# A change to a kernel

A Trainium2 kernel in raw Bass. Each change is traced through the code before it is run; then its result is given, and at the end why.

## The inputs

From the reference program:

~~~python
D_MODEL = 1024
BATCH = 1
SEQ = 512
DEPTH = 2
M_HEADS = 4
M_DH = D_MODEL // M_HEADS
M_W = M_HEADS * M_DH
M_CHUNK = 128
CONV_W = 4
POOL_WINDOWS = (2, 4, 8, 16)
POOL_GROUPS = 4
POOL_W = D_MODEL
POOL_G = POOL_W // POOL_GROUPS
A_HEADS = 8
A_DK = 64
A_DV = 2 * A_DK
A_QK_W = A_HEADS * 2 * A_DK
A_V_W = A_HEADS * A_DV
Q_BLOCK = 128
ROPE_THETA = 10000.0
N_BRANCH = 3
FF = -(-8 * D_MODEL // (3 * 256)) * 256
NORM_EPS = 1e-6
NEG_BIG = -1e30
SPLIT_SIZES = (M_W, M_W, M_W, M_W, M_HEADS, M_HEADS, POOL_W, A_QK_W, A_QK_W, A_V_W, N_BRANCH * D_MODEL)
N_IN = sum(SPLIT_SIZES)
kernel_name = "hybrid_mlstm_pool_diffattn_block"
_drawn_inputs = setup_inputs
def setup_inputs(seed: int = 0) -> dict:
    key = jax.random.key(seed)
    ks = jax.random.split(key, 18)
    f32 = jnp.float32
    def nrm(k, shape, scale):
        return jax.random.normal(k, shape, f32) * scale
    x = nrm(ks[0], (BATCH, SEQ, D_MODEL), 1.0)
    g_mix = 1.0 + nrm(ks[1], (DEPTH, D_MODEL), 0.02)
    w_in = nrm(ks[2], (DEPTH, D_MODEL, N_IN), D_MODEL ** -0.5)
    b_i = nrm(ks[3], (DEPTH, M_HEADS), 0.1)
    b_f = jnp.linspace(3.0, 6.0, M_HEADS, dtype=f32)[None, :] + nrm(ks[4], (DEPTH, M_HEADS), 0.1)
    b_if = jnp.concatenate([b_i, b_f], axis=-1)
    conv_qk = nrm(ks[5], (DEPTH, CONV_W, 2 * M_W), CONV_W ** -0.5)
    w_m_out = nrm(ks[6], (DEPTH, M_W, D_MODEL), M_W ** -0.5)
    w_pool = nrm(ks[7], (DEPTH, POOL_GROUPS, POOL_G, POOL_G), POOL_G ** -0.5)
    pool_scale = 1.0 + nrm(ks[8], (DEPTH, POOL_W), 0.02)
    g_qk = 1.0 + nrm(ks[9], (DEPTH, 2, A_DK), 0.02)
    lam_p = nrm(ks[10], (DEPTH, 4, A_DK), 0.1)
    g_diff_head = 1.0 + nrm(ks[11], (DEPTH, A_DV), 0.02)
    w_diff_out = nrm(ks[12], (DEPTH, A_V_W, D_MODEL), A_V_W ** -0.5)
    w_out = nrm(ks[13], (DEPTH, D_MODEL, D_MODEL), D_MODEL ** -0.5)
    g_ffn = 1.0 + nrm(ks[14], (DEPTH, D_MODEL), 0.02)
    w_gate_up = nrm(ks[15], (DEPTH, D_MODEL, 2 * FF), D_MODEL ** -0.5)
    w_down = nrm(ks[16], (DEPTH, FF, D_MODEL), FF ** -0.5)
    return {"x": x, "g_mix": g_mix, "w_in": w_in, "b_if": b_if, "conv_qk": conv_qk,
            "w_m_out": w_m_out, "w_pool": w_pool, "pool_scale": pool_scale, "g_qk": g_qk,
            "lam_p": lam_p, "g_diff_head": g_diff_head, "w_diff_out": w_diff_out, "w_out": w_out,
            "g_ffn": g_ffn, "w_gate_up": w_gate_up, "w_down": w_down}
def setup_inputs(seed=0):
    import zlib
    import numpy as np
    out = dict(_drawn_inputs(seed))
    spreads = {}
    factors = {'pool_scale': 4.774, 'g_qk': 3.693, 'g_diff_head': 5.014, 'g_ffn': 3.064}
    for name, (base, spread) in spreads.items():
        noise = np.random.default_rng([zlib.crc32(name.encode()), seed]).standard_normal(out[name].shape)
        drawn = base * np.exp(spread * noise) if base else spread * noise
        out[name] = __import__('jax').numpy.asarray(drawn.astype(out[name].dtype))
    for name, factor in factors.items():
        out[name] = (out[name] * factor).astype(out[name].dtype)
    return out
~~~

## The kernel

This version passes the check below. Parts that the changes do not touch are left out, as marked.

~~~python
import concourse.bass as bass
from concourse import mybir
from concourse.alu_op_type import AluOpType as ALU
F32 = mybir.dt.float32
F32R = mybir.dt.float32r
ACT = mybir.ActivationFunctionType
AX = mybir.AxisListType
P = 128
D = 1024
S = 512
DEPTH = 2
KT = D // P
NB = S // P
FF = 2816
FT = FF // P
UC = 256
MH, MDH = 4, 256
AH, DK = 8, 64
EPS = 1e-6
NEG_BIG = -1e30
C_MQ, C_MK, C_MV, C_IF, C_PU = 0, D, 2 * D, 4 * D, 4 * D + 2 * MH
# ... lines 22 to 29 stand in the diff
for _n, _u, _v in SECTIONS:
    UBASE[_n], VBASE[_n] = UPL, VPL
    UPL, VPL = UPL + _u, VPL + _v
DOWN_K = ((0, 8), (8, 8), (16, 6))
R_GMIX, R_GFFN, R_PSC, R_CONV, R_GDH = 0, KT, 2 * KT, 3 * KT, 3 * KT + 64
NROWS = R_GDH + 1
K_ID, K_MASK, K_BIG, K_ONE, K_HOT, K_CNT, K_LAM, K_COS = 0, 128, 256, 384, 512, 516, 532, 536
# ... lines 37 to 41 left out
def build_trunk(nc, x, g_mix, w_in, b_if, conv_qk, w_m_out, w_pool, pool_scale, g_qk, lam_p, g_diff_head,
                w_diff_out, w_out, g_ffn, w_gate_up, w_down, consts, out):
    base = (nc.sbuf_base + 31) // 32 * 32
    KB = 1024
    def at(name, offset, shape, dt=F32):
        return nc.alloc_sbuf_tensor_at(name, shape, dt, offset=base + offset)
    h_hi = at("h_hi", 0, [P, KT, S], F32R)
    h_lo = at("h_lo", 16 * KB, [P, KT, S], F32R)
    raw = [at(f"raw{s}", (32 + 8 * s) * KB, [P, KT, UC]) for s in range(2)]
    w_hi = [at(f"w_hi{s}", (48 + 8 * s) * KB, [P, KT, UC], F32R) for s in range(2)]
    w_lo = [at(f"w_lo{s}", (64 + 8 * s) * KB, [P, KT, UC], F32R) for s in range(2)]
    Z1, Z2, Z3, Z4, ZT = 80 * KB, 112 * KB, 144 * KB, 160 * KB, 176 * KB
    qkn = at("qkn", Z1, [P, AH, 2, NB, P])
    o_sp = at("o_sp", Z1, [P, AH, 2, S], F32R)
# ... lines 56 to 62 stand in the diff
    gate = at("gate", Z3, [P, KT, S])
    mg = at("mg", Z4, [P, KT, S])
    act_hi = at("act_hi", Z1, [P, FT, S], F32R)
    act_lo = at("act_lo", Z1 + 44 * KB, [P, FT, S], F32R)
    xt = at("xt", ZT, [P, KT, S])
    glu = at("glu", ZT + 16 * KB, [P, 2, S])
# ... lines 69 to 80 left out
    osq = at("osq", ZT + 17 * KB, [P, NB, P])
    mc = at("mc", Z1, [P, 4, S])
    mvh = at("mvh", Z1 + 8 * KB, [P, NB, MDH])
    moh = at("moh", Z1 + 12 * KB, [P, NB, MDH])
    decay = at("decay", Z1 + 16 * KB, [P, 10 * P])
    hn = at("hn", Z1 + 21 * KB, [P, NB, MDH])
# ... lines 87 to 97 stand in the diff
    row_t = at("row_t", Z3 + 12 * KB, [P, S])
    row_u = at("row_u", Z3 + 14 * KB, [P, S])
    row_a = at("row_a", ZT + 16 * KB, [P, 10 * P])
    off = ZT + 22 * KB
# ... lines 102 to 113 left out
    kc, pcol, rb, ac, emt, ifn, lamt, bif, st, st_s, mx2, mp = (
# ... lines 115 to 121 left out
    lamp = at("lamp", Z4 + 14 * KB, [P, 2, DK])
    ident = kc[:, K_ID:K_ID + P]
    causal = kc[:, K_MASK:K_MASK + P]
    big = kc[:, K_BIG:K_BIG + P]
    ones = kc[:, K_ONE:K_ONE + P]
# ... lines 127 to 140 stand in the diff
    START_AT_1 = ("o_norm", "s_exp", "a_t", "o_lo", "m_decay", "m_num", "m_lo", "act_lo_done")
    bank_free = [sem["bank_free0"], sem["bank_free1"]]
    def unit(l, name, j):
        return l * UPL + (UBASE[name] + j)
    def tile(l, name, j):
        return l * VPL + (VBASE[name] + j)
    def wait_alone(eng, s, value):
        eng.wait_ge(s, value)
        eng.sem_inc(sem["waits_over"], 1)
    def tile_wait(eng, l, name, j, t):
        if t == 1:
            eng.wait_ge(sem["units_done"], unit(l, name, j) + 3)
        else:
            eng.wait_ge(sem["tile0_done"], tile(l, name, j // 3 if name == "dn" else j) + 1)
# ... lines 155 to 161 stand in the diff
        @block.sync
        def _(sp):
            sp.dma_start(kc[:, :], consts).then_inc(sem["const_loaded"], 16)
            sp.dma_start(xnat[:, :, :], x[0].rearrange("(b p) d -> p b d", p=P)).then_inc(sem["x_loaded"], 16)
            def load(l, name, j, s, src, kn=KT):
                need = sp.snap(unit(l, name, j) + 1)
                sp.wait_ge(sem["split_done"], need)
                sp.dma_start(raw[s][:, 0:kn, :], src).then_inc(raw_ready[s], 16)
            def columns(w, l, col, rows=D):
                return w[bass.ds(l, 1), :, bass.ds(col, UC)].rearrange("o (k p) n -> p (o k) n", p=P)
            def section(l, name, w, col, n):
                with sp.Fori(0, n // 2) as i:
                    for s in range(2):
                        load(l, name, 2 * i + s, s, columns(w, l, i * (2 * UC) + (col + s * UC)))
            with sp.Fori(0, DEPTH) as l:
# ... lines 177 to 187 stand in the diff
                section(l, "gm", w_in, C_GM, 4)
                section(l, "wm", w_m_out, 0, 4)
                section(l, "wo", w_out, 0, 4)
                with sp.Fori(0, FF // UC) as i:
                    for s in range(2):
                        load(l, "gu", 2 * i + s, s, columns(w_gate_up, l, i * UC + s * FF))
                with sp.Fori(0, 2) as i:
                    for j in range(6):
                        k0, kn = DOWN_K[j % 3]
                        src = w_down[bass.ds(l, 1), k0 * P:(k0 + kn) * P, bass.ds(i * (2 * UC) + (j // 3) * UC, UC)]
# ... lines 198 to 203 left out
        def _(pool):
# ... lines 205 to 207 left out
            pool.drain()
# ... lines 209 to 211 left out
            def square_sums(norm):
                for k in range(KT):
# ... lines 214 to 216 left out
                    else:
                        pool.drain()
# ... lines 219 to 223 left out
            for lay in range(DEPTH):
                one = slice(lay, lay + 1)
                for row, rows, src in ((R_GMIX, KT, g_mix[one].rearrange("o (t p) -> (o t) p", p=P)),
# ... lines 227 to 230 left out
                    pool.dma_start(prow[row:row + rows, lay, :], src).then_inc(sem["prow_loaded"], 16)
            square_sums(0)
            with pool.Fori(0, DEPTH) as l:
# ... lines 234 to 236 left out
                pool.dma_start(gqk[:, :, :], g_qk[one].rearrange("o a d -> o (a d)").to_broadcast([P, 2 * DK]).rearrange("p (a d) -> p a d", a=2)).then_inc(sem["small_loaded"], 16)
                pool.dma_start(lams[:, :, :], lam_p[one].rearrange("o a d -> o (a d)").to_broadcast([P, 4 * DK]).rearrange("p (a d) -> p a d", a=4)).then_inc(sem["small_loaded"], 16)
                with nc.allow_non_contiguous_dma(reason="eight columns of w_in"):
                    pool.dma_start(wif, w_in[one, :, C_IF:C_IF + 2 * MH].rearrange("o (k p) n -> p (o k) n", p=P)).then_inc(sem["if_loaded"], 16)
                norm_rstd(2 * l)
                wait_alone(pool, sem["xt_tile"], stream_tile(2 * l, KT))
# ... lines 243 to 274 stand in the diff
                pool.dma_start(xt[:, :, :].rearrange("p k s -> p (k s)"), xt_dram).then_inc(sem["xt_back"], 16)
                with pool.Fori(1, MH) as h:
                    wait_alone(pool, sem["m_hn"], l * MH + h)
                    vo_head(h)
# ... lines 279 to 282 left out
        def _(act):
            def copy(dst, src, scale=1.0):
                return nc.scalar.activation(dst, src, ACT.Identity, scale=scale)
            def split_hi(l, name, j, s, kn=KT):
                u = unit(l, name, j)
                act.wait_ge(sem["units_done"], u + 1)
                act.wait_ge(raw_ready[s], (u - s) * 8 + 16)
                copy(w_hi[s][:, 0:kn, :], raw[s][:, 0:kn, :]).then_inc(sem["hi_ready"], 1)
            def dense(l, name, i, evac, hooks=(None,) * 5, kn=KT, last_kn=KT, last=False, wait_tile=True):
                hooks = dict(enumerate(hooks))
                split_hi(l, name, 2 * i + 1, 1, kn)
                for s in range(2):
                    if s == 1 and not last:
                        split_hi(l, name, 2 * i + 2, 0, last_kn)
                    for t in range(2):
                        if hooks.get(2 * s + t):
                            hooks[2 * s + t]()
                        if evac:
                            if wait_tile:
                                tile_wait(act, l, name, 2 * i + s, t)
                            evac(s, t)
                if hooks.get(4):
                    hooks[4]()
            def stream_hi(norm, k, kk, gcol):
# ... lines 307 to 309 left out
                nc.scalar.activation(h_hi[:, bass.ds(k, 1), :].rearrange("p o s -> p (o s)"), tile_k, ACT.Identity,
                                     scale=pcol[:, bass.ds(gcol + k, 1)]).then_inc(sem["hhi_done"], 1)
# ... lines 312 to 340 left out
            def attn_ohi(l, h):
                act.wait_ge(sem["o_t"], l * AH + h + 1)
                nc.scalar.activation(o_sp[:, bass.ds(h, 1), 0, :].rearrange("p o s -> p (o s)"), B[5][:, :], ACT.Identity,
                                     scale=lamt[:, 4:5]).then_inc(sem["o_hi"], 1)
            def blocks(dst, t):
                for b in range(2):
                    n = 2 * t + b
                    ins = nc.scalar.activation(dst(n), bank[t][:, b * UC:(b + 1) * UC], ACT.Identity, scale=st[:, 44 + n:45 + n])
                ins.then_inc(bank_free[t], 1)
                act.drain().then_inc(sem["aev"], 1)
            def evac_qk(l, i, qk):
                def evac(s, t):
                    n = l * 16 + 8 * qk + 4 * i + 2 * s + t
                    wait_alone(act, sem["q_red"], n + 1)
                    for b in range(2):
                        ins = nc.scalar.activation(qsq[:, t, b * UC:(b + 1) * UC], bank[t][:, b * UC:(b + 1) * UC], ACT.Square,
                                                   scale=st[:, 44 + 2 * t + b:45 + 2 * t + b])
                    ins.then_inc(sem["q_sq"], 1)
                    blocks(lambda b: qkn[:, bass.ds(i * 4 + 2 * s, 2), qk, b, :], t)
                return evac
            def evac_nat(i, dst):
# ... lines 362 to 367 stand in the diff
                        attn_probs(l, h - 1, (0, 1, 2, 3))
                def before1():
                    if tail:
                        attn_osq(l, h - 1)
                def before2():
                    attn_qk(l, h)
                def before3():
                    attn_exp(l, h, (0, 1))
                def after():
                    if tail:
                        attn_ohi(l, h - 1)
                    attn_exp(l, h, (2, 3))
                dense(l, name, i, evac, (before0, before1, before2, before3, after))
            for k in range(KT):
                stream_hi(0, k, k, R_GMIX)
            def layer_head(l):
# ... lines 384 to 386 left out
                copy(wif_hi[:, :, :], wif).then_inc(sem["if_hi"], 1)
            with act.Fori(0, DEPTH) as l:
                split_hi(l, "aq", 0, 0)
                dense(l, "aq", 0, evac_qk(l, 0, 0), (lambda: act.wait_ge(sem["rstd_done"], 2 * l + 1), None, None, None, None))
                layer_head(l)
                dense(l, "aq", 1, evac_qk(l, 1, 0))
                with act.Fori(0, 2) as i:
                    dense(l, "ak", i, evac_qk(l, i, 1))
# ... lines 395 to 405 stand in the diff
                    attn_probs(l, AH - 1, (0, 1, 2, 3))
                def tail1():
                    attn_osq(l, AH - 1)
                def tail3():
                    attn_ohi(l, AH - 1)
                def rows_log():
# ... lines 412 to 415 left out
                    act.drain()
                    nc.scalar.activation(row_u[0:MH, :], row_t[0:MH, :], ACT.Exp, scale=-1.0)
                    act.drain()
                    nc.scalar.activation(row_t[0:MH, :], row_u[0:MH, :], ACT.Ln, bias=1.0).then_inc(sem["row_log"], 1)
                def rows_emt():
# ... lines 421 to 441 stand in the diff
                        act.wait_ge(sem["gate_out"], (2 * l + which) * KT + n + 1)
                        g = gate[:, bass.ds(n, 1), :].rearrange("p o s -> p (o s)")
                        nc.scalar.activation(g, g, ACT.Tanh, scale=0.5).then_inc(sem["gate_done"], 1)
                    return tanh
                with act.Fori(0, 2) as i:
                    dense(l, "ga", i, gate_tanh(0, i), wait_tile=False)
                with act.Fori(0, 2) as i:
                    dense(l, "wd", i, None)
                def m_front_decay(h):
                    hd = l * MH + h + 1
                    act.wait_ge(sem["m_diag"], hd)
                    act.wait_ge(sem["m_num"], l * MH + h + 1)
                    for jc in range(NB):
                        for sc in range(jc + 1):
                            src = mdiag[:, jc, :] if sc == jc else B[3][:, jc * P:(jc + 1) * P]
# ... lines 457 to 459 left out
                    ins.then_inc(sem["m_decay"], 1)
                def m_front_tanh(h):
                    for k in range(4):
                        act.wait_ge(sem["m_conv"], (l * MH + h) * 4 + k + 1)
                        if k:
                            act.wait_ge(sem["m_c"], (l * MH + h) * 4 + k)
                        nc.scalar.activation(mth[:, :], mc[:, k, :], ACT.Tanh, scale=0.5).then_inc(sem["m_th"], 1)
                def m_tail_tanh(h):
                    act.wait_ge(sem["m_vo"], (l * MH + h + 1) * 32)
                    nc.scalar.activation(moh[:, :, :], moh[:, :, :], ACT.Tanh, scale=0.5).then_inc(sem["m_tanh"], 1)
                def m_tail_hi(h):
                    act.wait_ge(sem["m_ht"], l * MH + h + 1)
                    for v in range(2):
                        copy(hm_sp[:, bass.ds(h, 1), v, :].rearrange("p o s -> p (o s)"), B[4 + v][:, :], 0.5).then_inc(sem["m_hi"], 1)
# ... lines 474 to 476 left out
                        nc.scalar.activation(tg[:, t, :], tg[:, t, :], ACT.Tanh, scale=0.5).then_inc(sem["tg_done"], 1)
# ... lines 478 to 499 left out
                    act.wait_ge(sem["merged_val"], l * KT + n + 1)
                    copy(merged_hi[:, bass.ds(n, 1), :].rearrange("p o s -> p (o s)"), mg[:, bass.ds(n, 1), :].rearrange("p o s -> p (o s)"), 0.5).then_inc(sem["merged_hi_done"], 1)
# ... lines 502 to 506 left out
                    dense(l, "wo", i, stream_tiles(2 * l + 1, l * NROWS + R_GFFN, i), wait_tile=False)
                def evac_gu(i):
                    def evac(s, t):
                        n = l * (2 * FF // UC) + 2 * i + t
                        if s == 0:
                            act.wait_ge(sem["glu_in"], n + 1)
                            nc.scalar.activation(gate_t[:, t, :], glu[:, t, :], ACT.Tanh, scale=0.5).then_inc(sem["glu_t"], 1)
                        else:
                            act.wait_ge(sem["glu_v"], n + 1)
                            copy(act_hi[:, bass.ds(i * 2 + t, 1), :].rearrange("p o s -> p (o s)"), glu[:, t, :]).then_inc(sem["act_hi_done"], 1)
# ... lines 517 to 526 left out
        def _(dve):
            V = nc.vector
            def flat(a):
                return a.rearrange("p o s -> p (o s)")
# ... lines 531 to 534 left out
            def dense(l, name, i, evac, hooks=(None,) * 5, kn=KT, last_kn=KT, last=False):
                hooks = dict(enumerate(hooks))
                split_lo(l, name, 2 * i + 1, 1, kn)
                for s in range(2):
                    if s == 1 and not last:
                        split_lo(l, name, 2 * i + 2, 0, last_kn)
                    for t in range(2):
                        if hooks.get(2 * s + t):
                            hooks[2 * s + t]()
                        if evac:
                            evac(s, t)
                if hooks.get(4):
                    hooks[4]()
            dve.wait_ge(sem["const_loaded"], 16)
            V.memset(mx2[:, 20:21], 0.0).then_inc(sem["units_done"], 2)
# ... lines 550 to 595 left out
                    dve.wait_ge(sem["aev"], read_out(l, "av", 0))
# ... lines 597 to 617 left out
            def attn_combine(l, h, qb):
# ... lines 619 to 625 left out
                dve.drain()
                V.tensor_scalar(e[:, 1, 0:n], e[:, 1, 0:n], rs[:, 2 * qb + 1:2 * qb + 2], lamt[:, 5:6], ALU.mult, ALU.mult)
                dve.drain()
                V.scalar_tensor_tensor(probs[:, o:o + n], e[:, 0, 0:n], rs[:, 2 * qb:2 * qb + 1], e[:, 1, 0:n],
                                       ALU.mult, ALU.add).then_inc(sem["s_comb"], 1)
            def attn_oss(l, h):
                dve.wait_ge(sem["o_sq"], l * AH + h + 1)
                V.tensor_reduce(mx2[:, 16:20], osq[:, :, :], AX.X, ALU.add)
                dve.drain()
                V.tensor_scalar(st[:, 32:36], mx2[:, 16:20], 1.0 / P, EPS, ALU.mult, ALU.add).then_inc(sem["o_ss"], 1)
            def attn_onorm(l, h):
                dve.wait_ge(sem["o_rstd"], l * AH + h + 1)
                V.tensor_tensor(osq[:, :, :], B[0][:, :].rearrange("p (b d) -> p b d", b=NB),
                                st[:, 36:40].unsqueeze(2).to_broadcast([P, NB, P]), ALU.mult).then_inc(sem["o_norm"], 1)
            def attn_olo(l, h):
                dve.wait_ge(sem["o_hi"], l * AH + h + 1)
                V.scalar_tensor_tensor(flat(o_sp[:, bass.ds(h, 1), 1, :]), B[5][:, :], lamt[:, 4:5],
                                       flat(o_sp[:, bass.ds(h, 1), 0, :]).bitcast(F32), ALU.mult, ALU.subtract).then_inc(sem["o_lo"], 1)
            def scaled_out(l, name, i, dst, done, first=None):
                def evac(s, t):
                    tile_wait(dve, l, name, 2 * i + s, t)
                    V.tensor_tensor(dst(s, t), bank[t][:, :], rb[:, :], ALU.mult).then_inc(bank_free[t], 1)
# ... lines 648 to 654 stand in the diff
                return scaled_out(l, name, i, lambda s, t: flat(gate[:, bass.ds(i * 4 + (2 * s + t), 1), :]), "gate_out")
            def attention_step(l, name, i, h, evac=None, tail=True):
                def before0():
                    attn_rope(l, h)
                def before1():
                    if tail:
                        attn_oss(l, h - 1)
                        attn_onorm(l, h - 1)
                def before3():
                    attn_max(l, h, 0)
                    attn_max(l, h, 1)
                    attn_combine(l, h, 0)
                    attn_combine(l, h, 1)
                def after():
                    if tail:
                        attn_olo(l, h - 1)
                    attn_max(l, h, 2)
                    attn_max(l, h, 3)
                    attn_combine(l, h, 2)
                    attn_combine(l, h, 3)
                dense(l, name, i, evac, (before0, before1, None, before3, after))
            with dve.Fori(0, DEPTH) as l:
# ... lines 677 to 682 left out
                V.tensor_reduce(lamt[:, 0:2], lamp[:, :, :], AX.X, ALU.add).then_inc(sem["lam_sum"], 1)
# ... lines 684 to 692 left out
                V.tensor_tensor(wif_lo[:, :, :], wif, wif_hi[:, :, :].bitcast(F32), ALU.subtract).then_inc(sem["if_split"], 1)
                dve.wait_ge(sem["lam_exp"], l + 1)
                V.tensor_tensor(lamt[:, 6:7], lamt[:, 3:4], lamt[:, 2:3], ALU.subtract)
                dve.drain()
# ... lines 697 to 700 left out
                dve.drain()
                V.tensor_scalar(table["qst"][:, :], table["qst"][:, :], 1.0 / DK, EPS, ALU.mult, ALU.add).then_inc(sem["q_ss"], 1)
                dve.wait_ge(sem["if_done"], l + 1)
                V.tensor_tensor(ifn[:, :].rearrange("p (b c) -> p b c", b=NB), B[0][:, 0:NB * 8].rearrange("p (b c) -> p b c", b=NB),
                                st[:, 44:48].unsqueeze(2).to_broadcast([P, NB, 8]), ALU.mult).then_inc(sem["ifn_done"], 1)
                with dve.Fori(0, 2) as i:
                    dense(l, "av", i, None)
                attention_step(l, "vo", 0, 0, tail=False)
# ... lines 709 to 716 stand in the diff
                    dve.wait_ge(sem["row_log"], l + 1)
                    r = slice(0, MH)
                    V.scalar_tensor_tensor(row_u[r, :], row_b[r, :], 0.0, row_t[r, :], ALU.min, ALU.subtract)
                    dve.drain()
# ... lines 721 to 723 left out
                    dve.drain()
                    V.tensor_tensor(row_i[r, :], row_i[r, :], row_b[r, :], ALU.subtract)
                    V.memset(row_t[r, 0:P], 0.0)
                    dve.drain()
                    for c in range(NB):
# ... lines 729 to 732 left out
                        dve.drain()
                        if c < NB - 1:
                            end = (c + 1) * P - 1
                            V.tensor_tensor(mp[r, c + 1:c + 2], row_m[r, end:end + 1], row_b[r, end:end + 1], ALU.add)
                            V.tensor_scalar(row_a[r, pair_off(c + 1) * P:(pair_off(c + 1) + c + 1) * P],
                                            row_a[r, pair_off(c) * P:pair_off(c + 1) * P], row_b[r, end:end + 1], None, ALU.add)
                            dve.drain()
                    V.tensor_tensor(row_u[r, :], row_b[r, :], row_m[r, :], ALU.add).then_inc(sem["row_ready"], 1)
                def rows_cols():
# ... lines 742 to 767 stand in the diff
                    def evac(s, t):
                        tile_wait(dve, l, "wd", 2 * i + s, t)
                        g = flat(gate[:, bass.ds(i * 4 + (2 * s + t), 1), :])
                        V.scalar_tensor_tensor(g, g, 1.0, bank[t][:, :], ALU.add, ALU.mult).then_inc(bank_free[t], 1)
                    return evac
                wait_alone(dve, sem["gate_done"], (2 * l + 1) * KT)
                with dve.Fori(0, 2) as i:
                    dense(l, "wd", i, evac_wd(i))
                def evac_gp(i):
                    def evac(s, t):
                        n = 4 * i + 2 * s + t
                        if n >= 1:
                            join(n - 1)
                        tile_wait(dve, l, "gp", 2 * i + s, t)
                        V.tensor_tensor(tg[:, t, :], bank[t][:, :], rb[:, :], ALU.mult).then_inc(bank_free[t], 1)
# ... lines 783 to 788 stand in the diff
                    V.tensor_tensor(mg[:, n, :], mg[:, n, :], gate[:, n, :], ALU.add)
                def m_select(h):
                    V.tensor_scalar(selh[0:MH, :], ones[0:MH, :], kc[0:MH, bass.ds(h + K_HOT, 1)], None, ALU.mult).then_inc(sem["m_sel"], 1)
                def m_mask(h):
                    dve.wait_ge(sem["m_mb"], l * MH + h + 1)
                    V.tensor_tensor(mdiag[:, :, :], B[3][:, :].rearrange("p (b j) -> p b j", b=NB),
                                    big.unsqueeze(1).to_broadcast([P, NB, P]), ALU.add).then_inc(sem["m_diag"], 1)
                def m_conv(h):
                    for k in range(4):
                        src = mqk[:, bass.ds(h, 1), k, :].rearrange("p o s -> p (o s)") if not isinstance(h, int) else mqk[:, h, k, :]
                        w = lambda tap: pcol[:, bass.ds(l * NROWS + h * 2 + (R_CONV + tap * 16 + (k // 2) * 8 + k % 2), 1)]
                        V.tensor_scalar(mc[:, k, :], src, w(3), None, ALU.mult)
                        for r in range(1, 4):
                            dve.drain()
                            ins = V.scalar_tensor_tensor(mc[:, k, r:S], src[:, 0:S - r], w(3 - r), mc[:, k, r:S], ALU.mult, ALU.add)
                        ins.then_inc(sem["m_conv"], 1)
                def m_silu(h):
                    for k in range(4):
                        dve.wait_ge(sem["m_th"], (l * MH + h) * 4 + k + 1)
                        V.scalar_tensor_tensor(mc[:, k, :], mth[:, :], 1.0, mc[:, k, :], ALU.add, ALU.mult).then_inc(sem["m_c"], 1)
                def m_weigh(h):
                    hd = l * MH + h + 1
                    dve.wait_ge(sem["m_s"], hd)
                    dve.wait_ge(sem["m_decay"], hd + 1)
# ... lines 813 to 818 left out
                    ins.then_inc(sem["m_sp"], 1)
                def m_norm(h):
                    hd = l * MH + h + 1
                    dve.wait_ge(sem["m_num"], hd + 1)
                    dve.wait_ge(sem["m_tanh"], hd)
# ... lines 824 to 839 left out
                    ins.then_inc(sem["m_hn"], 1)
                def m_lo(h):
                    hd = l * MH + h + 1
                    dve.wait_ge(sem["m_hi"], 2 * hd)
# ... lines 844 to 846 left out
                    ins.then_inc(sem["m_lo"], 1)
# ... lines 848 to 862 left out
                dve.wait_ge(sem["units_done"], unit(l, "wd", 4) + 2)
# ... lines 864 to 871 left out
                def evac_wm(i):
                    def evac(s, t):
                        tile_wait(dve, l, "wm", 2 * i + s, t)
                        n = i * 4 + (2 * s + t)
                        V.scalar_tensor_tensor(ytmp[:, t, :], flat(gate[:, bass.ds(n, 1), :]), 1.0, bank[t][:, :], ALU.add, ALU.mult).then_inc(bank_free[t], 1)
                        dve.drain()
                        m = flat(mg[:, bass.ds(n, 1), :])
                        V.tensor_tensor(m, m, ytmp[:, t, :], ALU.add).then_inc(sem["merged_val"], 1)
                        dve.wait_ge(sem["merged_hi_done"], l * KT + n + 1)
                        V.scalar_tensor_tensor(flat(merged_lo[:, bass.ds(n, 1), :]), m, 0.5, flat(merged_hi[:, bass.ds(n, 1), :]).bitcast(F32),
                                               ALU.mult, ALU.subtract).then_inc(sem["merged_lo_done"], 1)
                    return evac
                wait_alone(dve, sem["gate_done"], (2 * l + 2) * KT)
                with dve.Fori(0, 2) as i:
                    dense(l, "wm", i, evac_wm(i))
                def evac_wo(i):
                    def evac(s, t):
                        tile_wait(dve, l, "wo", 2 * i + s, t)
                        k = i * 4 + (2 * s + t)
                        xk = flat(xt[:, bass.ds(k, 1), :])
                        V.tensor_tensor(xk, xk, bank[t][:, :], ALU.add).then_inc(bank_free[t], 1)
                        dve.drain().then_inc(sem["xt_tile"], 1)
                        stream_lo(2 * l + 1, k, l * NROWS + R_GFFN)
# ... lines 895 to 898 left out
                def evac_gu(i):
                    def evac(s, t):
                        n = l * (2 * FF // UC) + 2 * i + t
                        tile_wait(dve, l, "gu", 2 * i + s, t)
                        if s == 0:
                            V.tensor_tensor(glu[:, t, :], bank[t][:, :], rb[:, :], ALU.mult).then_inc(bank_free[t], 1)
                            dve.drain().then_inc(sem["glu_in"], 1)
                        else:
                            V.scalar_tensor_tensor(glu_up[:, t, :], bank[t][:, :], 0.5, rb[:, :], ALU.mult, ALU.mult).then_inc(bank_free[t], 1)
                            dve.wait_ge(sem["glu_t"], n + 1)
                            V.scalar_tensor_tensor(glu[:, t, :], gate_t[:, t, :], 1.0, glu[:, t, :], ALU.add, ALU.mult)
                            dve.drain()
                            V.tensor_tensor(glu[:, t, :], glu[:, t, :], glu_up[:, t, :], ALU.mult)
                            dve.drain().then_inc(sem["glu_v"], 1)
                            dve.wait_ge(sem["act_hi_done"], n + 1)
                            V.tensor_tensor(flat(act_lo[:, bass.ds(i * 2 + t, 1), :]), glu[:, t, :], flat(act_hi[:, bass.ds(i * 2 + t, 1), :]).bitcast(F32),
                                            ALU.subtract).then_inc(sem["act_lo_done"], 1)
# ... lines 916 to 935 left out
        def _(pe):
            mm, tr = nc.tensor.matmul, nc.tensor.transpose
            def dense(l, name, i, natural, a_hi, a_lo, kn=KT, hooks=None, first_k=None):
                hooks = hooks or {}
# ... lines 940 to 942 left out
                for s in range(2):
                    pe.wait_ge(sem["split_done"], unit(l, name, 2 * i + s) + 3)
                    for t in range(2):
                        pe.wait_ge(bank_free[t], tile(l, name, 2 * i + s) + 1)
                        for half in range(2):
                            if 4 * s + 2 * t + half in hooks:
                                hooks[4 * s + 2 * t + half]()
                            if natural:
                                b = 2 * t + half
                                tok = slice(b * P, (b + 1) * P)
                                dst = bank[t][:, half * UC:(half + 1) * UC]
# ... lines 954 to 978 left out
            def attn_tqk(l, h):
                pe.wait_ge(sem["q_roped"], l * AH + h + 1)
                src = e1[:, :, :].rearrange("p a (b d) -> p a b d", b=NB)
# ... lines 982 to 1010 left out
                pe.wait_ge(sem["aev"], read_out(l, "av", 4))
# ... lines 1012 to 1022 left out
            def attn_hooks(l, h, tail=True):
                hooks = {4: lambda: attn_tqk(l, h), 5: lambda: (attn_scores(l, h, 0), attn_scores(l, h, 1)),
# ... lines 1025 to 1043 left out
            with pe.Fori(0, DEPTH) as l:
# ... lines 1045 to 1049 left out
                for b in range(NB):
                    tok = slice(b * P, (b + 1) * P)
                    dst = B[0][:, b * 8:(b + 1) * 8]
# ... lines 1053 to 1057 left out
                with pe.Fori(0, 2) as i:
                    dense(l, "av", i, True, h_hi, h_lo)
                dense(l, "vo", 0, True, h_hi, h_lo, hooks=attn_hooks(l, 0, tail=False))
                with pe.Fori(1, 4) as i:
# ... lines 1062 to 1067 stand in the diff
                    wait_alone(pe, sem["ifn_done"], l + 1)
                    for a in range(2):
                        for b in range(NB):
                            ins = tr(B[a][0:MH, b * P:(b + 1) * P], ifn[:, b * 8 + a * MH:b * 8 + (a + 1) * MH], ident)
# ... lines 1072 to 1077 left out
                        ins = tr(B[1][:, n * MH:(n + 1) * MH], row_a[0:MH, n * P:(n + 1) * P], ident[0:MH, 0:MH])
                    ins.then_inc(sem["row_t2"], 1)
                last = AH - 1
                dense(l, "mk", 0, False, stream_hi, stream_lo, hooks={
# ... lines 1082 to 1090 stand in the diff
                with pe.Fori(0, 2) as i:
                    dense(l, "wd", i, False, lambda s, k: o_sp[:, k, 0, :], lambda s, k: o_sp[:, k, 1, :])
                def m_spread(h):
                    pe.wait_ge(sem["m_sel"], l * MH + h + 1)
                    pe.wait_ge(sem["m_decay"], l * MH + h + 1)
                    mm(B[3][:, :], selh[0:MH, :], row_m[0:MH, :], start=True, stop=True).then_inc(sem["m_mb"], 1)
                def m_scores(h):
                    pe.wait_ge(sem["m_c"], (l * MH + h + 1) * 4)
# ... lines 1099 to 1103 left out
                    ins.then_inc(sem["m_s"], 1)
                def m_values(h):
                    hd = l * MH + h + 1
                    pe.wait_ge(sem["m_sp"], hd)
                    pe.wait_ge(sem["m_vo"], hd * 32)
# ... lines 1109 to 1114 left out
                    ins.then_inc(sem["m_num"], 1)
                def m_turn(h):
                    pe.wait_ge(sem["m_hn"], l * MH + h + 1)
                    pe.wait_ge(sem["m_lo"], l * MH + h + 1)
# ... lines 1119 to 1121 left out
                    ins.then_inc(sem["m_ht"], 1)
                def m_hooks(h, tail=True):
                    hooks = {0: lambda: m_spread(h), 6: lambda: m_scores(h)}
# ... lines 1125 to 1134 left out
                wait_alone(pe, sem["m_lo"], l * MH + MH + 1)
# ... lines 1136 to 1139 left out
                wait_alone(pe, sem["merged_lo_done"], l * KT + KT)
# ... lines 1141 to 1145 left out
                pe.wait_ge(sem["act_lo_done"], (l + 1) * FT + 1)
                for j in range(12):
                    s = j % 2
                    k0, kn = DOWN_K[j % 3]
# ... lines 1150 to 1159 left out
                            ins.then_inc(sem["units_done"], 1)
# ... lines 1161 to 1206 left out
~~~

## The check

Each version is built for the chip and then run in the instruction-level simulator with its race detector on. The run must end, and the outputs must be finite and agree with the reference within bounds. A version can fail by a data race, a semaphore race, a deadlock, NaN or inf, wrong values, a read of memory that it has not written, or a refusal by the build. The simulator fills memory that was never written with NaN and refuses most reads of bytes that still belong to an earlier tile. The race detector takes semaphore waits and drains, with what follows from them, as order. Queue order serves between TensorE's matmuls and transposes, except in the row-tile case below; on another engine it does not order a compute instruction's write after an earlier compute instruction's read, whatever the distance. It also counts as data races, when nothing orders them, two engines on one PSUM bank and 32-partition quadrant, reads included; two matmuls from different row tiles of one tiling mode into one bank and quadrant; and two Pool instructions in which different Q7 cores both read or both write the same 16 partitions, the cores being counted from each operand's start partition. A wait on an engine's compute instruction covers its earlier compute instructions. Most reads of SBUF or PSUM bytes last written under another tensor's name are refused, padding included.

## Change 1, to the kernel above

~~~diff
--- before.py
+++ after.py
@@ -22,8 +22,8 @@
 C_AQ = C_PU + D
 C_GM = C_AQ + 3 * D
 C_GP, C_GA = C_GM + D, C_GM + 2 * D
-SECTIONS = [("aq", 4, 4), ("ak", 4, 4), ("av", 4, 4), ("vo", 8, 8), ("pu", 4, 4), ("mq", 4, 4), ("mk", 4, 4),
-            ("pool", 4, 4), ("ga", 4, 4), ("wd", 4, 4), ("gp", 4, 4), ("gm", 4, 4), ("wm", 4, 4), ("wo", 4, 4),
+SECTIONS = [("aq", 4, 4), ("ak", 4, 4), ("av", 4, 4), ("vo", 8, 8), ("pu", 4, 4), ("pool", 4, 4),
+            ("mq", 4, 4), ("mk", 4, 4), ("ga", 4, 4), ("wd", 4, 4), ("gp", 4, 4), ("gm", 4, 4), ("wm", 4, 4), ("wo", 4, 4),
             ("gu", 2 * FF // UC, 2 * FF // UC), ("dn", 12, 4)]
 UBASE, VBASE = {}, {}
 UPL = VPL = 0
@@ -56,7 +56,9 @@
     merged_hi = at("merged_hi", Z1, [P, KT, S], F32R)
     merged_lo = at("merged_lo", Z1 + 16 * KB, [P, KT, S], F32R)
     xnat = at("xnat", Z1, [P, NB, D])
-    vo = at("vo", Z2, [P, NB, 2 * D])
+    vo = at("vo", Z2, [P, 2 * MH, NB, UC])
+    p_hi = at("p_hi", Z2, [P, KT, S], F32R)
+    p_lo = at("p_lo", Z2 + 16 * KB, [P, KT, S], F32R)
     mqk = at("mqk", Z2, [P, MH, 4, S])
     hm_sp = at("hm_sp", Z2, [P, MH, 4, S], F32R)
     av = at("av", Z3, [P, NB, D])
@@ -87,11 +89,9 @@
     mth = at("mth", Z1 + 25 * KB, [P, S])
     mdiag = at("mdiag", Z1 + 27 * KB, [P, NB, P])
     selh = at("selh", Z1 + 29 * KB, [P, P])
-    pl = [at(f"pl{s}", ZT + (0 + 4 * s) * KB, [P, 2, S], F32R) for s in range(2)]
-    ph = [at(f"ph{s}", ZT + (8 + 4 * s) * KB, [P, 2, S], F32R) for s in range(2)]
     qsq = at("qsq", Z3, [P, 2, S])
-    pa = at("pa", Z3, [P, 2, S])
-    pb = at("pb", Z3 + 4 * KB, [P, 2, S])
+    pa = at("pa", ZT, [P, 2, S])
+    pb = at("pb", ZT + 4 * KB, [P, 2, S])
     ytmp = at("ytmp", ZT + 16 * KB, [P, 2, S])
     row_i = at("row_i", Z3 + 8 * KB, [P, S])
     row_b = at("row_b", Z3 + 10 * KB, [P, S])
@@ -127,14 +127,14 @@
     bank = [nc.alloc_psum_tensor(f"dense{t}", [P, S], F32) for t in range(2)]
     B = [nc.alloc_psum_tensor(f"side{t}", [P, S], F32) for t in range(6)]
     xt_dram = nc.dram_tensor("xt_spill", [P, KT * S], F32, kind="Internal").ap()
-    vo_dram = nc.dram_tensor("vo_spill", [S, 2 * D], F32, kind="Internal").ap()
+    vo_dram = nc.dram_tensor("vo_spill", [P, 2 * MH, NB * UC], F32, kind="Internal").ap()
     sem_names = """raw_ready0 raw_ready1 hi_ready split_done units_done tile0_done
         bank_free0 bank_free1 const_loaded x_loaded xt_in_t xt_tile gate_out tg_out glu_in sq_done sq_summed ms_done ms_sb rstd_done diag_done
         rb_done hhi_done hlo_done prow_loaded prow_t dve_out small_loaded rope_done lam_sum lam_exp lam_done
         if_loaded if_hi if_split if_done ifn_done spilled xt_back aev q_sq q_red q_ss q_rstd q_roped q_t q_tsb s_done s_max s_exp
         s_comb a_t a_tsb o_done o_sq o_ss o_rstd o_norm o_t o_hi o_lo row_t1 row_log row_ready row_t2 row_cols emt_cols
         vo_spilled m_sel m_mb m_diag m_decay m_conv m_th m_c m_s m_sp m_num m_vo m_tanh m_hn m_ht m_hi m_lo
-        p_sum p_pool p_hi p_lo tg_done gate_done merged_val merged_hi_done merged_lo_done glu_t glu_v act_hi_done act_lo_done
+        pooled p_hi p_lo pool_out tg_done gate_done merged_val merged_hi_done merged_lo_done glu_t glu_v act_hi_done act_lo_done
         waits_over fin_t fin_sb stored vo_done""".split()
     sem = {n: nc.alloc_semaphore(n) for n in sem_names}
     raw_ready = [sem["raw_ready0"], sem["raw_ready1"]]
@@ -155,7 +155,7 @@
     def read_out(l, name, j):
         return l * (2 * VBASE["pu"]) + 2 * (VBASE[name] + j)
     def dve_out(l, name, j):
-        return l * (2 * (VBASE["pool"] - VBASE["pu"])) + 2 * (VBASE[name] + j - VBASE["pu"])
+        return l * (2 * (VBASE["ga"] - VBASE["mq"])) + 2 * (VBASE[name] + j - VBASE["mq"])
     def stream_tile(norm, k):
         return norm * KT + k
     with nc.Block() as block:
@@ -177,11 +177,11 @@
                 section(l, "aq", w_in, C_AQ, 12)
                 section(l, "vo", w_in, C_MV, 8)
                 section(l, "pu", w_in, C_PU, 4)
-                section(l, "mq", w_in, C_MQ, 8)
                 with sp.Fori(0, 2) as i:
                     for s in range(2):
                         g = w_pool[bass.ds(l, 1), bass.ds(2 * i + s, 1)].rearrange("o g (k p) n -> p (o g k) n", p=P)
                         load(l, "pool", 2 * i + s, s, g, 2)
+                section(l, "mq", w_in, C_MQ, 8)
                 section(l, "ga", w_in, C_GA, 4)
                 section(l, "wd", w_diff_out, 0, 4)
                 section(l, "gp", w_in, C_GP, 4)
@@ -243,32 +243,36 @@
                 pool.dma_start(xt_dram, xt[:, :, :].rearrange("p k s -> p (k s)")).then_inc(sem["spilled"], 16)
                 wait_alone(pool, sem["q_ss"], l + 1)
                 inv_sqrt(table["qst"][:, :], table["qst"][:, :], AH * 16).then_inc(sem["q_rstd"], 1)
-                with pool.Fori(0, 3) as i:
+                for i, units in enumerate(((0, 4), (4, 6), (6, 8))):
                     attention_out(l, i)
-                wait_alone(pool, sem["aev"], read_out(l, "vo", 8))
-                pool.dma_start(vo_dram.rearrange("(b p) c -> p b c", p=P), vo[:, :, :]).then_inc(sem["vo_spilled"], 16)
+                    wait_alone(pool, sem["aev"], read_out(l, "vo", units[1]))
+                    pool.dma_start(vo_dram[:, units[0]:units[1], :],
+                                   vo[:, units[0]:units[1], :, :].rearrange("p u b c -> p u (b c)")).then_inc(sem["vo_spilled"], 16)
                 with pool.Fori(3, AH) as i:
                     attention_out(l, i)
                 wait_alone(pool, sem["o_done"], l * AH + AH)
-                wait_alone(pool, sem["dve_out"], dve_out(l, "mq", 0))
                 for g in range(4):
-                    src = mg[:, 2 * g:2 * g + 2, :]
-                    if g >= 1:
-                        wait_alone(pool, sem["p_pool"], l * 4 + g)
+                    w = 2 << g
+                    wait_alone(pool, sem["pool_out"], l * KT + 2 * g + 2)
+                    y = mg[:, 2 * g:2 * g + 2, :]
+                    src = y
                     for n in range(g + 1):
                         dst = (pa, pb)[n % 2]
-                        w = 1 << n
-                        pool.tensor_copy(dst[:, :, 0:w], src[:, :, 0:w])
-                        last = pool.tensor_tensor(dst[:, :, w:S], src[:, :, w:S], src[:, :, 0:S - w], ALU.add)
-                        if n < g:
-                            pool.drain()
+                        v = 1 << n
+                        pool.tensor_copy(dst[:, :, 0:v], src[:, :, 0:v])
+                        pool.tensor_tensor(dst[:, :, v:S], src[:, :, v:S], src[:, :, 0:S - v], ALU.add)
+                        pool.drain()
                         src = dst
-                    last.then_inc(sem["p_sum"], 1)
-                wait_alone(pool, sem["vo_spilled"], 16 * (l + 1))
+                    pool.tensor_tensor(src[:, :, 0:w], src[:, :, 0:w], kc[:, K_CNT:K_CNT + w].unsqueeze(1).to_broadcast([P, 2, w]), ALU.mult)
+                    pool.tensor_scalar(src[:, :, w:S], src[:, :, w:S], 1.0 / w, None, ALU.mult)
+                    pool.drain()
+                    pool.tensor_tensor(y, src[:, :, :], y, ALU.subtract).then_inc(sem["pooled"], 1)
+                    pool.drain()
+                wait_alone(pool, sem["vo_spilled"], 48 * (l + 1))
                 def vo_head(h):
-                    with nc.allow_non_contiguous_dma(reason="a head's columns"):
-                        pool.dma_start(mvh[:, :, :], vo_dram[:, bass.ds(h * MDH, MDH)].rearrange("(b p) c -> p b c", p=P)).then_inc(sem["m_vo"], 16)
-                        pool.dma_start(moh[:, :, :], vo_dram[:, bass.ds(h * MDH + D, MDH)].rearrange("(b p) c -> p b c", p=P)).then_inc(sem["m_vo"], 16)
+                    for dst, u in ((mvh, h), (moh, h + MH)):
+                        pool.dma_start(dst[:, :, :].rearrange("p b c -> p (b c)"),
+                                       vo_dram[:, bass.ds(u, 1), :].rearrange("p o n -> p (o n)")).then_inc(sem["m_vo"], 16)
                 wait_alone(pool, sem["units_done"], unit(l, "wd", 4) + 2)
                 vo_head(0)
                 wait_alone(pool, sem["spilled"], 16 * (l + 1))
@@ -362,6 +366,14 @@
                 def evac(s, t):
                     blocks(lambda b: dst[:, b, bass.ds(i * (2 * UC) + s * UC, UC)], t)
                 return evac
+            def evac_vo(i):
+                def evac(s, t):
+                    blocks(lambda b: vo[:, bass.ds(2 * i + s, 1), b, :].rearrange("p o c -> p (o c)"), t)
+                return evac
+            def evac_pu(i):
+                def evac(s, t):
+                    copy(p_hi[:, bass.ds(i * 4 + (2 * s + t), 1), :].rearrange("p o s -> p (o s)"), bank[t][:, :]).then_inc(sem["p_hi"], 1)
+                return evac
             def attention_step(l, name, i, h, evac, tail=True):
                 def before0():
                     if tail:
@@ -395,11 +407,14 @@
                 wait_alone(act, sem["q_red"], (l + 1) * 16 + 2)
                 with act.Fori(0, 2) as i:
                     dense(l, "av", i, evac_nat(i, av))
-                attention_step(l, "vo", 0, 0, evac_nat(0, vo), tail=False)
+                attention_step(l, "vo", 0, 0, evac_vo(0), tail=False)
                 with act.Fori(1, 4) as i:
-                    attention_step(l, "vo", i, i, evac_nat(i, vo))
+                    attention_step(l, "vo", i, i, evac_vo(i))
+                wait_alone(act, sem["vo_spilled"], 16 * (3 * l + 1))
                 with act.Fori(0, 2) as i:
-                    attention_step(l, "pu", i, i + 4, None)
+                    attention_step(l, "pu", i, i + 4, evac_pu(i))
+                dense(l, "pool", 0, None, kn=2, last_kn=2)
+                dense(l, "pool", 1, None, kn=2)
                 with act.Fori(0, 2) as i:
                     attention_step(l, "mq", i, i + 6, None)
                 def tail0():
@@ -421,21 +436,7 @@
                     act.wait_ge(sem["row_t2"], l + 1)
                     nc.scalar.activation(emt[:, :], B[0][:, 0:4 * MH], ACT.Exp, scale=-1.0).then_inc(sem["emt_cols"], 1)
                 dense(l, "mk", 0, None, (tail0, tail1, None, tail3, rows_log))
-                dense(l, "mk", 1, None, (None, None, None, rows_emt, None), last_kn=2)
-                def pool_hi(g):
-                    act.wait_ge(sem["p_pool"], l * 4 + g + 1)
-                    if g >= 2:
-                        act.wait_ge(sem["units_done"], unit(l, "pool", g - 1) + 2)
-                    copy(ph[g % 2][:, :, :], mg[:, 2 * g:2 * g + 2, :]).then_inc(sem["p_hi"], 1)
-                def evac_pool(i):
-                    def evac(s, t):
-                        n = 2 * (2 * i + s) + t
-                        nc.scalar.activation(mg[:, n, :], bank[t][:, :], ACT.Identity,
-                                             scale=pcol[:, bass.ds(l * NROWS + (R_PSC + n), 1)]).then_inc(bank_free[t], 1)
-                    return evac
-                pool_hi(0)
-                dense(l, "pool", 0, evac_pool(0), (lambda: pool_hi(1), None, lambda: pool_hi(2), None, lambda: pool_hi(3)), kn=2, last_kn=2)
-                dense(l, "pool", 1, evac_pool(1), kn=2)
+                dense(l, "mk", 1, None, (None, None, None, rows_emt, None))
                 def gate_tanh(which, i):
                     def tanh(s, t):
                         n = i * 4 + (2 * s + t)
@@ -648,7 +649,21 @@
                     dve.drain().then_inc(sem[done], 1)
                 return evac
             def out_pu(l, i):
-                return scaled_out(l, "pu", i, lambda s, t: flat(mg[:, bass.ds(i * 4 + (2 * s + t), 1), :]), "dve_out")
+                def evac(s, t):
+                    n = i * 4 + (2 * s + t)
+                    dve.wait_ge(sem["p_hi"], l * KT + n + 1)
+                    V.tensor_tensor(flat(p_lo[:, bass.ds(n, 1), :]), bank[t][:, :], flat(p_hi[:, bass.ds(n, 1), :]).bitcast(F32),
+                                    ALU.subtract).then_inc(bank_free[t], 1)
+                    dve.drain().then_inc(sem["p_lo"], 1)
+                return evac
+            def out_pool(l, i):
+                def evac(s, t):
+                    n = 4 * i + 2 * s + t
+                    tile_wait(dve, l, "pool", 2 * i + s, t)
+                    V.scalar_tensor_tensor(mg[:, n, :], bank[t][:, :], pcol[:, bass.ds(l * NROWS + (R_PSC + n), 1)], rb[:, :],
+                                           ALU.mult, ALU.mult).then_inc(bank_free[t], 1)
+                    dve.drain().then_inc(sem["pool_out"], 1)
+                return evac
             def out_mqk(l, name, i, j):
                 return scaled_out(l, name, i, lambda s, t: flat(mqk[:, bass.ds(i * 2 + s, 1), j + t, :]), "dve_out")
             def out_gate(l, name, i):
@@ -709,8 +724,10 @@
                 with dve.Fori(1, 4) as i:
                     attention_step(l, "vo", i, i)
                 with dve.Fori(0, 2) as i:
+                    wait_alone(dve, sem["vo_spilled"], 16 * (3 * l + i + 2))
                     attention_step(l, "pu", i, i + 4, out_pu(l, i))
-                wait_alone(dve, sem["vo_spilled"], 16 * (l + 1))
+                dense(l, "pool", 0, out_pool(l, 0), kn=2, last_kn=2)
+                dense(l, "pool", 1, out_pool(l, 1), kn=2)
                 with dve.Fori(0, 2) as i:
                     attention_step(l, "mq", i, i + 6, out_mqk(l, "mq", i, 0))
                 def rows_scan():
@@ -742,26 +759,7 @@
                     dve.wait_ge(sem["row_t2"], l + 1)
                     V.tensor_copy(ac[:, :], B[1][:, 0:40]).then_inc(sem["row_cols"], 1)
                 dense(l, "mk", 0, out_mqk(l, "mk", 0, 2), (None, lambda: (attn_oss(l, AH - 1), attn_onorm(l, AH - 1)), None, None, lambda: attn_olo(l, AH - 1)))
-                def pooled(g):
-                    w = 2 << g
-                    src = (pa, pb)[g % 2]
-                    dve.wait_ge(sem["p_sum"], l * 4 + g + 1)
-                    V.scalar_tensor_tensor(src[:, :, 0:w], src[:, :, 0:w], float(w),
-                                           kc[:, K_CNT:K_CNT + w].unsqueeze(1).to_broadcast([P, 2, w]), ALU.mult, ALU.mult)
-                    dve.drain()
-                    V.scalar_tensor_tensor(mg[:, 2 * g:2 * g + 2, :], src[:, :, :], 1.0 / w, mg[:, 2 * g:2 * g + 2, :],
-                                           ALU.mult, ALU.subtract).then_inc(sem["p_pool"], 1)
-                def pool_lo(g):
-                    dve.wait_ge(sem["p_hi"], l * 4 + g + 1)
-                    if g >= 2:
-                        dve.wait_ge(sem["units_done"], unit(l, "pool", g - 1) + 2)
-                    V.tensor_tensor(pl[g % 2][:, :, :], mg[:, 2 * g:2 * g + 2, :], ph[g % 2][:, :, :].bitcast(F32), ALU.subtract).then_inc(sem["p_lo"], 1)
-                dense(l, "mk", 1, out_mqk(l, "mk", 1, 2), (None, rows_scan, None, rows_cols, None), last_kn=2)
-                pooled(0)
-                pool_lo(0)
-                dense(l, "pool", 0, None, (lambda: (pooled(1), pool_lo(1)), None, lambda: (pooled(2), pool_lo(2)), None,
-                                           lambda: (pooled(3), pool_lo(3))), kn=2, last_kn=2)
-                dense(l, "pool", 1, None, kn=2)
+                dense(l, "mk", 1, out_mqk(l, "mk", 1, 2), (None, rows_scan, None, rows_cols, None))
                 with dve.Fori(0, 2) as i:
                     dense(l, "ga", i, out_gate(l, "ga", i))
                 def evac_wd(i):
@@ -783,6 +781,7 @@
                         dve.drain().then_inc(sem["tg_out"], 1)
                     return evac
                 def join(n):
+                    dve.wait_ge(sem["pooled"], l * 4 + n // 2 + 1)
                     dve.wait_ge(sem["tg_done"], l * KT + n + 1)
                     V.scalar_tensor_tensor(mg[:, n, :], tg[:, n % 2, :], 1.0, mg[:, n, :], ALU.add, ALU.mult)
                     dve.drain()
@@ -1062,6 +1061,10 @@
                     dense(l, "vo", i, True, h_hi, h_lo, hooks=attn_hooks(l, i))
                 with pe.Fori(0, 2) as i:
                     dense(l, "pu", i, False, stream_hi, stream_lo, hooks=attn_hooks(l, i + 4))
+                for i in range(2):
+                    part = lambda p: lambda s, k: p[:, 2 * (2 * i + s) + k, :]
+                    inputs = {4 * s: (lambda s=s: pe.wait_ge(sem["p_lo"], l * KT + 2 * (2 * i + s) + 2)) for s in range(2)}
+                    dense(l, "pool", i, False, part(p_hi), part(p_lo), kn=2, hooks=inputs)
                 with pe.Fori(0, 2) as i:
                     dense(l, "mq", i, False, stream_hi, stream_lo, hooks=attn_hooks(l, i + 6))
                 def rows_in():
@@ -1082,9 +1085,6 @@
                     0: lambda: attn_tprobs(l, last, (0, 1)), 1: lambda: attn_tprobs(l, last, (2, 3)),
                     2: lambda: attn_values(l, last), 4: lambda: attn_tout(l, last), 6: rows_in})
                 dense(l, "mk", 1, False, stream_hi, stream_lo, hooks={6: rows_out})
-                for i in range(2):
-                    for_unit = {4 * s: (lambda s=s: pe.wait_ge(sem["p_lo"], l * 4 + (2 * i + s) + 1)) for s in range(2)}
-                    dense(l, "pool", i, False, lambda s, k: ph[s][:, k, :], lambda s, k: pl[s][:, k, :], kn=2, hooks=for_unit)
                 with pe.Fori(0, 2) as i:
                     dense(l, "ga", i, False, stream_hi, stream_lo)
                 wait_alone(pe, sem["o_lo"], l * AH + AH + 1)
~~~

### Trace

1. The diff, in order.
- `SECTIONS`: "pool" moves ahead of "mq"; `UBASE`/`VBASE` of pool, mq and mk change.
- Buffers: `vo` becomes [P, 8, NB, 256]; new `p_hi` at Z2 and `p_lo` at Z2+16 KB; `ph`/`pl` go; `pa`/`pb` move from Z3 to ZT and ZT+4 KB.
- `vo_dram` is laid out per partition and unit; semaphores `pooled` and `pool_out` replace `p_sum` and `p_pool`.
- `dve_out` counts mq and mk only.
- SP: pool weights load before mq.
- Pool: three spills on `vo_spilled`; window sums, scaling and subtraction after the group matmul; `vo_head` reads units.
- ACT: `evac_vo`, `evac_pu`, a `vo_spilled` wait, pool dense without evacuation.
- DVE: `out_pu` makes `p_lo`, `out_pool` makes `mg`, `vo_spilled` waits, `join` waits on `pooled`.
- PE: the pool matmuls move before mq and read `p_hi`/`p_lo`.

2. Numbering. Old and new prefixes before "ga" both total 40 units, so later counts are unchanged. New `VBASE`: pu 20, pool 24, mq 28, mk 32, ga 36. `dve_out` gives 2*(36-28)=16 per layer, and only `out_mqk` increments it: 8 units of 2 tiles, 16. `read_out` still uses `VBASE["pu"]`=20. Any left-out uses of `dve_out` cannot be checked.

3. Algebra. Is the reordering valid? `rb` varies by token, the group matmul mixes channels, and the window mixes tokens. The new path computes W·p, multiplies by the pool scale and `rb`, then windows and subtracts. `pcol` is constant along a partition, so it commutes with the window. The old head used float(w)*cnt and then 1/w; the new one uses cnt on columns 0:w and 1/w on the rest. Equal.

4. Weight splits. The pu loop at i=1 splits pool unit 0 with `last_kn` = KT, while `load(..., g, 2)` fills only two slices of `raw[0]`. Slices 2 to 7 hold the earlier pu unit under the same name, finite. Both split engines copy them, and PE with `kn=2` never multiplies them. Pool 0 passes `last_kn=2`, and pool 1 splits mq 0 with the full KT. No stale value reaches a result.

5. PSUM evacuation in pu. ACT's `dense` calls `tile_wait` since `wait_tile` defaults to True, then copies to `p_hi` and increments. DVE waits for l*8+n+1: n=0 gives 1, n=7 gives 8, layer 1 ends at 16. DVE then reads the same bank after ACT finished and alone increments `bank_free`, once per tile. No bank conflict. Pool tiles are freed once too, by `out_pool`, after `tile_wait`.

6. PE inputs. For unit u, the wait is `p_lo` >= l*8+2u+2, and the slices read are 2u and 2u+1. First 2, last 8. `p_lo` is incremented by a drain after the write, and it follows `p_hi`. Later `mqk` writes over Z2 follow mq tile signals; TensorE matmuls complete in program order, which covers the pool reads.

7. Pool-engine arithmetic. The g=0 wait is `pool_out` >= 2, g=3 needs 8. For g=3, n=0..3 writes pa, pb, pa, pb, each trip ending in a drain. The shifted add and copy write disjoint columns. Head multiply and tail scaling are disjoint too, then a drain, the subtraction with its `pooled` increment, and another drain before pa is reused. All operands start at partition 0 in SBUF. `join(n)` waits l*4+n//2+1, so n=0,1 need 1 and n=7 needs 4. Is ZT free for pa? Pool first waits `o_done` for all eight heads, which closes values and their inputs; `osq` begins at ZT+17 KB, past pb's end at 8 KB. The later `xt` load is issued after the final drain. Other ZT names lie in left-out lines.

8. Deadlock among spills and attention. `attention_out(l,0)` serves the tail in step 1; then Pool needs `aev` through unit 4, finished at the end of step 1. Likewise unit 6 in step 2 and unit 8 in step 3. `attention_out(l,3)` follows for pu 0. No cycle on these lines.

9. Which bytes do the spills release? Each vo unit is 4*256*4 = 4 KB. Spill A covers units 0-3, Z2 to Z2+16 KB, exactly `p_hi`. Spill B covers 4-5, `p_lo` tiles 0-3; spill C covers 6-7, tiles 4-7. The thresholds intend A for ACT at 16*(3l+1), then B and C for DVE at 16*(3l+2) and 16*(3l+3). The byte ranges are right.

10. Does the threshold name the DMA? All three end in `.then_inc(sem["vo_spilled"], 16)`. Between issues Pool runs `attention_out` and waits on `aev`, which is raised by ACT evacuations, not by a DMA's landing. ACT reaches `wait_alone(act, sem["vo_spilled"], 16 * (3 * l + 1))` only after all four vo steps, so for l=0 A, B and C may all be outstanding. The value 16 can come from A, from B finishing first, or from parts of several. The Trainium skill (DMA: Bandwidth & Descriptors) states that two DMAs through one engine or queue are not ordered in completion, and that two in flight on one semaphore can satisfy a threshold before the earlier lands. No printed line makes Pool wait for A before B.

11. Follow it on. If B supplies the 16, ACT's first `copy(p_hi...)` overwrites unit 0 while A may still read it. DVE's wait for 32 has the same fault between A, B and C. Its wait for 48 is the total and is sound, as is Pool's 48*(l+1). That total also separates layers: layer 1 starts from a settled 48, then meets the same ambiguity at 64 and 80.

12. Could existing DMA patterns excuse it? `m_vo` waits for both transfers of a head (32), and the next pair is issued after `m_hn`, which DVE raises once both have been used. `raw_ready` is one semaphore per slot with `split_done` between loads. Neither waits for part of a set in flight.

13. Spill readback: `vo_head` reads unit h and h+4 in the same partition and (b c) order that was written, after the total. Values match.

14. Weighing. Arithmetic, banks, counts and space close. The partial waits on `vo_spilled` do not: different increments can meet them on any schedule that leaves the spills unordered. The dependent data race on Z2 is a consequence, so the semaphore race is expected to be reported first. The remaining doubt is whether the detector takes one Pool queue's transfers as completing in order.

Verdict before the run: it fails with a semaphore race (chance of passing: 27 in 100).

### Result

The version failed with a semaphore race.

~~~text
SemaphoreRace: Activation (I-1826) waits for semaphore $167 vo_spilled >= 16, which can be met by Pool (I-841) (incremented it to 16) and also by Pool (I-861) (incremented it to 48): on hardware the wait may pass after either.
~~~

## Trying a fix

Step 10 found this: Activation's I-1826 is the `3 * l + 1` wait, and Pool's I-841 (to 16) and I-861 (to 48) are spills sharing `vo_spilled`. Pool must await the earlier total before issuing spills 1 and 2, which also makes DVE's thresholds exact.

~~~diff
--- before.py
+++ after.py
@@ -247,4 +247,6 @@
                     attention_out(l, i)
                     wait_alone(pool, sem["aev"], read_out(l, "vo", units[1]))
+                    if i:
+                        wait_alone(pool, sem["vo_spilled"], 16 * (3 * l + i))
                     pool.dma_start(vo_dram[:, units[0]:units[1], :],
                                    vo[:, units[0]:units[1], :, :].rearrange("p u b c -> p u (b c)")).then_inc(sem["vo_spilled"], 16)
~~~

Per layer the second spill follows 48*l+16 and the third 48*l+32, so each later increment comes after those that ACT or DVE counted; the existing total wait separates layers. The awaited transfers are already issued, so no cycle arises, and no semaphore or buffer is added. What remains is a hidden fault: `pa` and `pb` at ZT, where left-out tensors may still be read, or an uncovered access to `mg`. Chance of passing: 77 in 100.

The patched version passed the check.

The run confirms that the patched version has no race that the check can see; it was not run on a chip. The patch cures the fault: Pool issues a spill only once the one before it has landed, so each partial count has one meaning. It gives up the overlap between spills, and the `attention_out` calls that follow also stand behind that wait. The hidden faults that the forecast feared, in part a guess at left-out lines, did not show.

## Why change 1 failed

The message shows the fault, and the Trainium skill's page on DMA has the cure: where a wait asks for less than the full total, one semaphore for each transfer in flight, or a wait for the earlier transfer before the next is issued. Before the change one spill per layer raised `vo_spilled`, and both waits asked for the full total, `16 * (l + 1)`.

A chip could be harmed: early increments of later spills on fast engines can fill the count while a slow engine still reads the first spill, and ACT's `p_hi` copy then overwrites `vo` (not run).

The trace in hindsight. The forecast before the failing run was right. Steps 10 and 11 decided it.

Step 2 is false in "both total 40 units": 4+4+4+8+4+4+4+4 is 36, as its own `VBASE` of 36 for ga shows.

Step 10's "B finishing first" and step 11's "If B supplies the 16" are false by the Trainium skill's DMA page. Each software-generated transfer posts one ordered increment on each of the 16 engines, so B's increment on an engine follows A's there. A 16 that comes too early is a mixture, which step 10 also lists.

The failing run settles step 14's doubt for these spills: the checker does not take their increments of `vo_spilled` as ordered, though one Pool queue carries them. Steps 2 and 7 left any unseen uses of `dve_out` and ZT open; the patched version passed with both as the change left them.

To carry over. When one DMA is split into several that share a semaphore, check each wait for less than the full total: unless the earlier transfers were waited for before the next was issued, the count does not say which one landed.
